# A change to a kernel

A Trainium2 kernel in raw Bass. Each change is traced through the code before it is run; then its result is given, and at the end why.

## The inputs

From the reference program:

~~~python
D_MODEL = 1024
BATCH = 1
SEQ = 256
DEPTH = 2
GRID_W = 64
CTX_LEN = 256
EPS = 1e-6
A_WIDTH = 512
A_CONV = 3
B_HEADS = 4
B_DK = 128
B_DV = 128
B_CONV = 3
B_CHUNK = 64
B_QK = B_HEADS * B_DK
B_VW = B_HEADS * B_DV
IN_EVEN = 3 * A_WIDTH + 2 * B_QK + 2 * B_VW + 4 * B_HEADS
MIX_EVEN = A_WIDTH + B_VW
C_HEADS = 8
C_Q_LORA = 384
C_KV_LORA = 256
C_NOPE = 128
C_ROPE = 64
C_VDIM = 128
C_QBLOCK = 128
IN_ODD = C_Q_LORA + C_KV_LORA + C_ROPE
MIX_ODD = C_HEADS * C_VDIM
ROPE_BASE = 10000.0
P_HEADS = 8
P_NKEYS = 128
P_NEXP = P_NKEYS * P_NKEYS
P_DKEY = 128
P_TOPK = 16
P_BLOCK = 128
N_EVEN = (DEPTH + 1) // 2
N_ODD = DEPTH // 2
kernel_name = 'hybrid_conv_deltanet_mla_peer_dit'
~~~

The reference program's inputs, by name, type and shape:

~~~text
x: float32 [1, 256, 1024]
c: float32 [1, 1024]
ctx: float32 [1, 256, 1024]
c_ctx: float32 [1024]
w_mod: float32 [2, 1024, 6144]
b_mod: float32 [2, 6144]
norm1: float32 [2, 1024]
norm2: float32 [2, 1024]
ev_w_in: float32 [1, 1024, 3600]
ev_a_conv: float32 [1, 3, 512]
ev_qkv_conv: float32 [1, 3, 1536]
ev_a_log: float32 [1, 2, 4]
ev_dt_bias: float32 [1, 2, 4]
ev_o_norm: float32 [1, 128]
ev_w_out: float32 [1, 1024, 1024]
od_w_in: float32 [1, 1024, 704]
od_q_norm: float32 [1, 384]
od_kv_norm: float32 [1, 256]
od_w_uq: float32 [1, 384, 1536]
od_w_ukv: float32 [1, 256, 2048]
od_w_out: float32 [1, 1024, 1024]
p_w_q: float32 [2, 1024, 1024]
p_keys: float32 [2, 8, 2, 128, 64]
p_u: float32 [2, 16384, 1024]
p_v: float32 [2, 16384, 1024]
norm_f: float32 [1024]
~~~

## The kernel

This version passes the check below. Parts that the changes do not touch are left out, as marked.

~~~python
from contextlib import ExitStack
import numpy as np
import concourse.bass as bass
from concourse import mybir
F32 = mybir.dt.float32
U32 = mybir.dt.uint32
ALU = mybir.AluOpType
ACT = mybir.ActivationFunctionType
AX = mybir.AxisListType.X
P = 128
D = 1024
KT = D // P
# ... lines 13 to 20 left out
PH = 8
# ... lines 22 to 39 left out
        self.sem = sem
# ... lines 41 to 46 left out
    def mark(self, ins, event):
        assert self.events[self.done] == event, (self.events[self.done], event)
        self.done += 1
        ins.then_inc(self.sem, 1)
class Steps:
    def __init__(self, eng, sem):
        self.eng, self.sem, self.n = eng, sem, 0
# ... lines 54 to 70 left out
def blank(n):
    for _ in range(n):
        yield
SECOND_CHUNK = 8
def both_chunks(chunk, s):
    def later(q):
        yield from blank(SECOND_CHUNK)
        yield from chunk(q)
# ... lines 79 to 89 left out
def beside(main, rest, part=lambda n: None):
    n = N_COLUMNS
    for i, _ in enumerate(y for y in main if y is not PART):
        for _ in range(2):
# ... lines 94 to 100 left out
def qkv_groups(s, g):
    if s:
        yield from blank(2)
# ... lines 104 to 116 left out
def rest_groups(s, g):
# ... lines 118 to 123 left out
        g.append(("bg", s, j))
        yield
    for t in (2 * s, 2 * s + 1):
# ... lines 127 to 132 stand in the diff
        yield
        for n in ("D", "KK", "QK"):
            g.extend((n, q, d) for d in range(2))
# ... lines 136 to 148 left out
    yield from both_chunks(chunk, s)
    if s == 0:
        g += [("ybT", 0), ("out0", 0, 0), ("out0", 0, 1), ("ybT", 1), ("out0", 1, 0)]
        g += [("ht", "p0", 0, h) for h in range(2)] + [("out0", 1, 1), ("q0a",)]
        g += [("ht", "p0", 1, h) for h in range(2)] + [("s0", 0, 0), ("q0b",), ("q0", 0, 2)]
# ... lines 154 to 160 stand in the diff
        g += [("s0", t, 3) for t in tiles]
    yield from blank(N_COLUMNS)
EARLY_TILES = (0, 1, 2)
# ... lines 164 to 167 left out
FIXED_BANK |= {("sc", HC + i): bank for i, bank in enumerate((0, 1, 2, 3, 1, 2, 2, 3))}
FIXED_BANK |= {("pT", HC + i): bank for i, bank in enumerate((0, 1, 0, 3, 3, 1, 2, 3))}
FIXED_BANK |= {("oT", p): bank for p, bank in enumerate((0, 0, 0, 1))}
FIXED_BANK |= {("s1", 2, 1, p): bank for p, bank in enumerate((1, 2))}
# ... lines 172 to 197 left out
def late_groups(g):
# ... lines 199 to 201 left out
    g += units("sc", 2) + units("pT", 1) + [("s1", 2, 1, p) for p in range(2)] + [("oT", 1)]
    g += units("pT", 2) + units("sc", 3) + [("oT", 2)] + units("pT", 3) + [("oT", 3)]
    g += [("out1", 3, 0), ("out1", 3, 1)] + pair(2, 2) + pair(2, 3)
# ... lines 205 to 210 stand in the diff
    first = [("ht", "m0", t, h) for t in (0, 1) for h in range(2)]
    for stages in (qkv_groups(0, first),):
        whole(stages)
    beside(mixer_groups(0, first), rest_groups(0, first))
    for names in WOVEN:
# ... lines 216 to 221 stand in the diff
    late_groups(second)
    return first + second
MODS = [(0, c) for c in (0, 2, 1, 3, *range(4, 12))] + [(1, c) for c in range(12)]
N_COLUMNS = 4
ROWS = 8
# ... lines 227 to 229 left out
    for _ in stages:
# ... lines 231 to 241 left out
def weight_loads():
    mods = [(("mod", i, c), ("mod", i, c)) for i, c in MODS]
    w_in = w_in_loads()
    loads = mods[:2] + w_in[:1] + mods[2:N_COLUMNS] + w_in[1:]
    places = list(FIRST_PLACES)
    loads += mods[N_COLUMNS:]
    loads += [(("w_out0", 0, c), ("out0", 1, c)) for c in range(2)]
# ... lines 249 to 251 left out
    loads += [(("w_out0", 1, c), ("out0", 3, c), c) for c in range(2)]
    loads += [(("w_q0", 1, c), ("q0", 1, 4 * c + 3), c) for c in range(2)]
    return loads
def build(nc, T, out):
    with ExitStack() as ctx:
        def sb(name, shape, dt=F32):
            return ctx.enter_context(nc.sbuf_tensor(name, shape, dt))
        def sem(name):
            return ctx.enter_context(nc.semaphore(name))
# ... lines 261 to 264 left out
        small = sb("small", [P, 1024])
# ... lines 266 to 289 left out
        mods = nc.dram_tensor("mods", (2, 2, 6, D), F32, kind="Internal").ap()
# ... lines 291 to 311 left out
        def mixer_memory(s):
# ... lines 313 to 332 left out
            if s == 0:
                m |= {"yb": area(15360, 4, 256), "kdK": area(12288, 2, 512), "R": [area(16384, 2, 512), area(5120, 2, 512)],
                      "tmp": [area(18432, 2, 512), area(6144, 2, 512)], "gate": area(19456, D),
                      "rows": area(8192, 2, 512), "modbc": area(0, 2, D), "hT": area(22528, KT, 256),
                      "qT": area(20480, PH, 256), "keys": area(12288, PH, 256), "osq": area(0, 2, 512)}
            else:
                w = lambda at, *shape: area(at, *shape, of=wring)
                m |= {"yb": area(20480, 4, 256), "kdK": w(10752, 2, 512), "R": [w(8192, 2, 512), w(5120, 2, 512)],
                      "tmp": [w(9216, 2, 512), w(6144, 2, 512)], "gate": w(8192, D),
                      "rows": w(9216, 2, 512), "modbc": w(10240, 2, D), "hT": w(8192, KT, 256),
# ... lines 343 to 351 left out
        peer_gate = area(10240, 2, D, of=wring)
# ... lines 353 to 391 left out
        peer_gate1 = area(5120, D, of=wring)
        gain_f = area(4096, D, of=wring)
        final = [area(21504, D), area(22528, D)]
        sT = small[:, 0:16]
        ab = small[:, 16:80].rearrange("p (t c) -> p t c", t=NTOK)
        ssq = small[:, 80:104]
        rstd = small[:, 104:128]
        alog = small[:, 128:136]
        dtb = small[:, 136:144]
        nexpa = small[:, 144:152]
        gdec = small[:, 152:184].rearrange("p (t c) -> p t c", t=NTOK)
        g1 = small[:, 184:216].rearrange("p (t c) -> p t c", t=NTOK)
        g2 = small[:, 216:248].rearrange("p (t c) -> p t c", t=NTOK)
# ... lines 405 to 410 stand in the diff
        def decay_to(d, t):
            at = 8 * d + 4 * (t % 2)
# ... lines 413 to 419 left out
        ossq = small[:, 376:392]
        orst = small[:, 392:408]
        lssq = small[:, 408:416]
        lrst = small[:, 416:424]
        smax = small[:, 424:440]
        nsmax = small[:, 440:456]
        ssum = small[:, 456:472]
        srec = small[:, 472:488]
        new_max, all_max, all_nmax, max_diff, alpha, new_sum, all_sum, all_rec, alpha_rec = (
            small[:, 840 + HC * i:840 + HC * i + HC] for i in range(9))
        sTin = small[:, 488:504]
        eps_col = small[:, 504:505]
        ogain = small[:, 512:640]
        GROUPS = group_names()
        N_FIRST = GROUPS.index(WOVEN[0][0])
        product = Order(sem("product_done"), GROUPS)
# ... lines 436 to 441 stand in the diff
        consts_landed = sem("consts_landed")
        ident_landed = sem("identity_landed")
# ... lines 444 to 449 left out
        bc_names = [("g0", 0), ("g0", 1), ("p0", 0), ("p0", 1), ("keys0", 0), ("keys0", 1),
                    ("m1",), ("lat",), ("g1",), ("p1",), ("keys1",), ("pg0",), ("pg1",), ("nf",)]
        bc_landed = {n: sem("landed_" + "_".join(map(str, n))) for n in bc_names}
        act_steps = sem("act_steps")
        dve_steps = sem("dve_steps")
        norm_events = ([(n, t) for s in range(2) for n in ("m0", "p0") for t in (2 * s, 2 * s + 1)]
# ... lines 456 to 492 left out
        x_ready = Order(sem("x_ready"), [("m0", t) for t in range(NTOK)] + [("p0", t) for t in range(NTOK)]
# ... lines 494 to 540 left out
        def out_bank(pe, name):
            bank, before = place_of[name]
            if before:
                pe.wait_ge(bank_free[bank], before)
            return ps[:, bank, :]
        def in_bank(eng, name):
            eng.wait_ge(product.sem, product.count(name))
            return ps[:, bank_of(name), :]
        def free_bank(ins, name):
            ins.then_inc(bank_free[bank_of(name)], 1)
        def taken(eng, name):
            bank, before = place_of[name]
            eng.wait_ge(bank_free[bank], before + 1)
# ... lines 554 to 569 left out
        def load_weight(sp, name, src):
# ... lines 571 to 575 left out
            sp.dma_start(weight_slot(slot), src).then_inc(w_landed[slot], 16)
# ... lines 577 to 579 left out
        def load_half(sp, i):
# ... lines 581 to 583 left out
            else:
                sp.wait_ge(product.sem, product.count((("out0", 1, 1), ("q0", 0, 3))[i // 2]))
            src = T["ev_w_in"][c][:, 2048 * half:2048 * half + 2048]
            sp.dma_start(half_slot(i), src).then_inc(half_landed[i % 4], 16)
# ... lines 588 to 631 left out
        def norm_act(act, stage, t, dst, first):
            e = ssq_ready.count((stage, t)) - 1
            act.wait_ge(*first)
# ... lines 635 to 637 left out
        def norm_dve(dve, step, stage, t, dst, gain, shift):
# ... lines 639 to 643 left out
            if shift is not None:
                step(last)
                last = nc.vector.tensor_tensor(dst, dst, shift, ALU.add)
            h_ready.mark(last, (stage, t))
        def norm_pe(pe, stage, t, src):
            pe.wait_ge(h_ready.sem, h_ready.count((stage, t)))
            for half in range(2):
                name = ("ht", stage, t, half)
                bank = out_bank(pe, name)
                for j in range(4):
                    c = 4 * half + j
                    last = nc.tensor.transpose(bank[:, j * P:(j + 1) * P], src[:, c * P:(c + 1) * P], const(IDENT))
                product.mark(last, name)
        def norm_take(eng, copy, stage, t, half, slot, dst=None):
            bank = in_bank(eng, ("ht", stage, t, half))
            free_bank(copy((hT if dst is None else dst)[:, 4 * half:4 * half + 4, tok(slot)], bank.rearrange("p (k t) -> p k t", k=4)),
                      ("ht", stage, t, half))
        def norm_scale_dve(dve, t, dst, stage="m0"):
# ... lines 662 to 664 left out
            h_ready.mark(nc.vector.tensor_scalar(dst, x[:, t, :], rstd[:, e:e + 1], None, ALU.mult), (stage, t))
# ... lines 666 to 697 left out
        def residual_half(dve, product_name, stage, t, c, gate, rows):
            cols = slice(512 * c, 512 * c + 512)
            bank = in_bank(dve, (product_name, t, c))
            free_bank(nc.vector.tensor_tensor(rows[:, c, :], bank, gate[:, cols], ALU.mult), (product_name, t, c))
# ... lines 702 to 706 left out
        def wait_stored(eng, n):
            for m in (n - 1, n):
                eng.wait_ge(rows_stored[m % 2], 32 * (m // 2 + 1))
        def mixer_dma(sp, s):
            m = MEM[s]
            last = 2 * s + 1
            if s == 1:
# ... lines 714 to 727 stand in the diff
                sp.wait_ge(h_ready.sem, h_ready.count(("p0", last)))
            else:
# ... lines 730 to 735 stand in the diff
            tiles = (2 * s, 2 * s + 1)
            def take_score(t, j):
                free_bank(copy(m["score"][:, t - 2 * s, 2 * j:2 * j + 2, :],
                               in_bank(act, ("s0", t, j)).rearrange("p (h n) -> p h n", h=2)), ("s0", t, j))
            def chunk(q):
# ... lines 741 to 750 left out
                yield from blank(3)
# ... lines 752 to 769 left out
                yield from blank(4)
# ... lines 771 to 776 left out
                yield from blank(2)
            yield from both_chunks(chunk, s)
            act.wait_ge(s_ready.sem, s_ready.count((2 * s + 1, 1)))
            act.wait_ge(product.sem, product.count(("dS", 2 * s + 1, 1)))
            for i, t in enumerate(tiles):
# ... lines 782 to 787 left out
            def take_yb(t):
                free_bank(copy(m["yb"][:, :, tok(t - tiles[0])], heads(in_bank(act, ("ybT", t)))), ("ybT", t))
            if s == 0:
                yield
                norm = lambda t: norm_act(act, "p0", t, m["hx2"][:, t, :], (x_ready.sem, x_ready.count(("m0", t))))
# ... lines 793 to 796 left out
                norm_take(act, copy, "p0", 0, 0, 0, m["hT"])
                norm(1)
                free_bank(copy(m["qT"][:, 0:2, tok(0)], two_heads(("q0a",))), ("q0a",))
                for half in range(2):
                    norm_take(act, copy, "p0", 1, half, 1, m["hT"])
# ... lines 802 to 806 left out
                        take_score(h % 2, (h - 2) // 2)
                yield
                return
# ... lines 810 to 817 stand in the diff
            yield
            for i, t in enumerate(tiles):
                norm_take(act, copy, "p0", t, 0, i, m["hT"])
                yield
            for _ in range(WEIGHT_STAGES):
                yield
            for h in range(PH):
                free_bank(copy(m["qT"][:, h, :], in_bank(act, ("q0", s, h))[:, 0:256]), ("q0", s, h))
                if h >= 2 and h % 2 == 0:
                    take_score(tiles[0], h // 2 - 1)
                yield
            take_score(tiles[0], 3)
            yield
        def mixer_dve(dve, s):
            V, step = nc.vector, dve_step
            m = MEM[s]
            tiles = (2 * s, 2 * s + 1)
# ... lines 835 to 845 left out
            def chunk(q):
# ... lines 847 to 867 left out
                for d in range(2):
                    taken(dve, ("KK", q, d))
                    b4 = beta[:, unit(q, d), 4 * d:4 * d + 4].unsqueeze(2).broadcast_to((P, HB, HALF))
# ... lines 871 to 972 left out
            yield from both_chunks(chunk, s)
            yield
            for i, t in enumerate(tiles):
# ... lines 976 to 987 left out
            if s == 0:
                dve.wait_ge(bc_landed["g0", s], 16)
                dve.wait_ge(bc_landed["p0", s], 16)
                def residual(t, c):
                    residual_half(dve, "out0", "m0", t, c, m["gate"], m["rows"])
                def norm(t):
                    norm_dve(dve, step, "p0", t, m["hx2"][:, t, :], m["modbc"][:, 1, :], m["modbc"][:, 0, :])
# ... lines 995 to 998 left out
                norm_take(dve, V.tensor_copy, "p0", 0, 1, 0, m["hT"])
# ... lines 1000 to 1003 left out
                first_ranks_dve(RANKS[0:2])
                yield
# ... lines 1006 to 1018 stand in the diff
            yield
            yield
            for i, t in enumerate(tiles):
                norm_take(dve, V.tensor_copy, "p0", t, 1, i, m["hT"])
                yield
            for _ in range(WEIGHT_STAGES):
                yield
            for h in range(PH):
                if h >= 2 and h % 2:
                    take_score(tiles[1], h // 2 - 1)
                yield
            take_score(tiles[1], 3)
            yield
        def accumulate(dst, pairs, first=True, last=True):
# ... lines 1033 to 1038 stand in the diff
            tiles = (2 * s, 2 * s + 1)
            def by_head(name, lhsT, rhs, op=M):
                bank = out_bank(pe, name)
                for h in range(HB):
                    dst = bank[:, h * P:(h + 1) * P]
                    last = (M(dst, lhsT(h), rhs(h), start=True, stop=True) if op is M else TR(dst, lhsT(h), rhs(h)))
# ... lines 1045 to 1047 left out
            def by_block(name, lhsT, rhs, plus=None):
                bank = over_blocks(out_bank(pe, name))
                for u in range(2 * HB):
                    for i in range(2):
                        dst, c = bank[rows_of(i), u, :], rows_of(i)
                        last = M(dst, lhsT[c, u, :], rhs[c, u, :], start=True, stop=plus is None)
                        if plus is not None:
                            last = M(dst, block_ident_(i), plus[c, u, :], start=False, stop=True)
# ... lines 1056 to 1064 left out
            def scores(t, j):
                pe.wait_ge(bc_landed["keys0", s], 16)
# ... lines 1067 to 1074 left out
            def first_scores():
                w = [weights(pe, ("w_out0", s, c)).rearrange("p (k n) -> p k n", k=KT) for c in range(2)]
                pe.wait_ge(ya_ready, 2)
                def from_a(t, c):
                    accumulate(out_bank(pe, ("out0", t, c)), [(m["ya"][:, k, tok(t)], w[c][:, k, :]) for k in range(4)],
                               True, False)
                def from_b(t, c):
                    taken(pe, ("ybT", t))
                    product.mark(accumulate(ps[:, bank_of(("out0", t, c)), :],
                                            [(m["yb"][:, k, tok(t)], w[c][:, 4 + k, :]) for k in range(4)], False, True),
                                 ("out0", t, c))
                def turn_b(t):
                    pe.wait_ge(yb_ready.sem, yb_ready.count(t))
                    by_head(("ybT", t), lambda h: m["oacc"][:, t, h * P:(h + 1) * P], ident, TR)
                def first_queries(t, name):
                    wq = weights(pe, ("w_q0", s, 0)).rearrange("p (k n) -> p k n", k=KT)
                    for half in range(2):
                        taken(pe, ("ht", "p0", t, half))
# ... lines 1093 to 1106 left out
                norm_pe(pe, "p0", 0, m["hx2"][:, 0, :])
# ... lines 1108 to 1202 left out
            yield from both_chunks(chunk, s)
# ... lines 1204 to 1207 left out
                yield
                return
            for i, t in enumerate(tiles):
# ... lines 1211 to 1217 stand in the diff
                taken(pe, ("ybT", t))
                for c in range(2):
                    w = weights(pe, ("w_out0", s, c)).rearrange("p (k n) -> p k n", k=KT)
                    bank = out_bank(pe, ("out0", t, c))
# ... lines 1222 to 1226 left out
                    product.mark(last, ("out0", t, c))
# ... lines 1228 to 1230 left out
            for i, t in enumerate(tiles):
                norm_pe(pe, "p0", t, m["hx2"][:, i, :])
                yield
            for _ in range(WEIGHT_STAGES):
                yield
            for t in tiles:
                for half in range(2):
                    taken(pe, ("ht", "p0", t, half))
            for h in range(PH):
# ... lines 1240 to 1245 left out
                if h >= 2:
                    scores(tiles[h % 2], h // 2 - 1)
                yield
            for t in tiles:
# ... lines 1250 to 1258 left out
        def woven_heads_pe(pe):
            m = MEM[0]
            for names in WOVEN:
                for name in names:
                    if name[0] == "q0":
                        first_query_of_head(pe, name[2])
                        continue
                    t, j = name[1:]
                    bank = out_bank(pe, name)
                    for k in range(2):
                        h = 2 * j + k
                        taken(pe, ("q0", 0, h))
                        last = nc.tensor.matmul(bank[:, 256 * k:256 * k + 256], m["qT"][:, h, tok(t)], m["keys"][:, h, :],
                                                start=True, stop=True)
                    product.mark(last, name)
                yield
        def woven_heads_act(act):
            copy, m = nc.scalar.copy, MEM[0]
            for names in WOVEN:
                for name in names:
                    if name[0] == "q0":
                        free_bank(copy(m["qT"][:, name[2], :], in_bank(act, name)[:, 0:256]), name)
                        continue
                    t, j = name[1:]
                    free_bank(copy(m["score"][:, t, 2 * j:2 * j + 2, :],
                                   in_bank(act, name).rearrange("p (h n) -> p h n", h=2)), name)
                yield
# ... lines 1286 to 1318 left out
        def qkv_pe(pe, s):
            M = nc.tensor.matmul
            h = MEM[s]["hT0"]
            tiles = (2 * s, 2 * s + 1)
# ... lines 1323 to 1376 left out
        def qkv_act(act, s):
# ... lines 1378 to 1382 left out
            if s:
                act.wait_ge(product.sem, product.count(("q0", 0, 7)))
                for i, t in enumerate((2, 3)):
# ... lines 1386 to 1435 left out
        def qkv_dve(dve, s):
# ... lines 1437 to 1443 left out
            if s:
                yield
                for i, t in enumerate((2, 3)):
# ... lines 1447 to 1449 left out
                for t in (2, 3):
                    modulated_dve(dve, s, t)
# ... lines 1452 to 1457 stand in the diff
                                        op0=ALU.mult, op1=ALU.min))
            dve.sem_inc(sp_dve, 1)
# ... lines 1460 to 1484 left out
            step(V.scalar_tensor_tensor(out=gdec[:, at, :], in0=g1[:, at, :], scalar=-1.0,
                                        in1=nexpa.unsqueeze(1).broadcast_to(across), op0=ALU.mult, op1=ALU.mult))
# ... lines 1487 to 1495 left out
        def rest_pe(pe, s):
            h = MEM[s]["hT0"]
            for b in range(4):
                bank = out_bank(pe, ("ga", s, b))
                for i in range(2):
                    w = w_in_block(pe, s, 1 + i, b)
                    last = accumulate(bank[:, 256 * i:256 * i + 256], [(w[:, k, :], h[:, k, :]) for k in range(KT)])
                    if i == 0:
                        yield
                product.mark(last, ("ga", s, b))
                yield
            for j in range(2):
                bank = out_bank(pe, ("bg", s, j))
                for i in range(2):
                    w = w_in_block(pe, s, 0, 2 * j + i)
                    last = accumulate(bank[:, 256 * i:256 * i + 256], [(w[:, k, :], h[:, k, :]) for k in range(KT)])
                    if i == 0:
                        yield
                product.mark(last, ("bg", s, j))
                yield
            for i in range(2):
                t = 2 * s + i
                bank = out_bank(pe, ("z", t))
                for half in range(2):
                    if s == 0:
                        w = weights(pe, ("w_in", 6))[:, 2048 * half:2048 * half + 2048]
                    else:
                        w = half_weights(pe, 6, half)
                    w = w.rearrange("p (k n) -> p k n", k=4)
                    last = accumulate(bank, [(h[:, 4 * half + k, tok(i)], w[:, k, :]) for k in range(4)],
                                      half == 0, half == 1)
                    if half == 0:
                        yield
                product.mark(last, ("z", t))
                yield
        def rest_act(act, s):
            A_, copy = nc.scalar.activation, nc.scalar.copy
            m = MEM[s]
            def scaled(b):
                taken(act, ("ga", s, b))
                xa_conv.mark(A_(m["ya"][:, b, :], m["u"][:, b % 2, :], ACT.Copy, scale=conv_w[:, b, 1:2]), (s, b))
            for b in range(4):
                yield
                if b >= 2:
                    taken(act, ("ga", s, b - 2))
                gate_taken.mark(copy(m["cg"][:, b % 2, :], in_bank(act, ("ga", s, b))[:, 0:256]), (s, b))
                if b >= 1:
                    scaled(b - 1)
                yield
            yield
            scaled(3)
            yield
            yield from blank(2)
            for t in (2 * s, 2 * s + 1):
                yield
                free_bank(A_(m["z"][:, t % 2, :], in_bank(act, ("z", t)), ACT.Silu), ("z", t))
                yield
# ... lines 1553 to 1616 left out
        def mod_dve(dve, n):
# ... lines 1618 to 1620 left out
            row = mod_row[n % ROWS]
            V.tensor_tensor(row, ps[:, 6 + n % 2, 0:P], row, ALU.add).then_inc(mod_taken, 1)
# ... lines 1623 to 1644 left out
        def first_block(block):
            @block.sync
            def _(sp):
# ... lines 1648 to 1657 left out
                sp.dma_start(small[:, 672:800], T["w_ab"]).then_inc(w_ab_landed, 16)
# ... lines 1659 to 1676 left out
            def _(pool):
# ... lines 1678 to 1686 left out
                pool.dma_start(alog, T["a_log"].partition_broadcast(P)).then_inc(consts_landed, 16)
                pool.dma_start(dtb, T["dt_bias"].partition_broadcast(P)).then_inc(consts_landed, 16)
                pool.dma_start(ogain, T["o_norm"].partition_broadcast(P)).then_inc(consts_landed, 16)
# ... lines 1690 to 1735 left out
            def _(pe):
# ... lines 1737 to 1747 left out
                first = first_half_pe(pe)
# ... lines 1749 to 1796 left out
        for n, (gk, slot) in enumerate(RING_SLOT.items()):
# ... lines 1798 to 1832 left out
        def head_act(act, G, par, rank_next, between=lambda: None):
            act.wait_ge(ranked, G + 1)
            for j in range(len(groups_of(G))):
                if j in STAGE_AT:
                    between()
# ... lines 1838 to 1856 left out
            else:
                nc.vector.tensor_tensor(by_banks(place), by_banks(place), straight_sum(T_), ALU.add).then_inc(peer_straight, 1)
            dve.wait_ge(peer_straight, T_ + 1)
# ... lines 1860 to 1866 stand in the diff
            else:
                dve.wait_ge(product.sem, product.count(("q1", 3, 3)))
            for i in range(2):
# ... lines 1870 to 1898 left out
        def head_pe(pe, G, between=lambda: None):
            for j, ks in enumerate(groups_of(G)):
                if j in STAGE_AT:
                    between()
# ... lines 1903 to 1920 left out
        def rank_dve(G, par):
# ... lines 1922 to 1933 left out
            step(*[V.max_index(top_idx[:, p, 8:16], top_val[:, p, 8:16], left) for p, _, left in both],
                 V.tensor_tensor(square, top_val[:, 0, :].unsqueeze(2).broadcast_to((P, TOPK, TOPK)),
# ... lines 1936 to 1951 left out
            step(V.tensor_tensor(onehot[:, :, :, :], iota16[:, :].unsqueeze(1).unsqueeze(1).broadcast_to(across),
                                 pos_ab[:, :, :].unsqueeze(3).broadcast_to(across), ALU.is_equal))
            yield
            step(V.tensor_tensor(onehot[:, :, :, :], onehot[:, :, :, :],
                                 top_idx[:, :, :].unsqueeze(2).broadcast_to(across), ALU.mult))
# ... lines 1957 to 1974 left out
        def rank_steps(rank, first, last):
            for _ in range(first, last):
                next(rank)
        def head_dve(dve, G, place, rank_next, rank_after, between=lambda starts: None, sum_before=lambda: None):
            for k in range(TOPK):
# ... lines 1980 to 1987 left out
                if k % GRP == GRP - 1:
                    between(k // GRP in STAGE_AT)
                else:
                    between(False)
# ... lines 1992 to 1999 left out
        def heads_dve(dve, heads, between=lambda starts: None, at_head=lambda G: None):
            first, last = heads[0] // PH, heads[-1] // PH
            ranks = {G: RANKS[G] for G in heads}
            for G in heads:
                T_ = G // PH
                at_head(G)
                head_dve(dve, G, tile_place(T_), ranks.get(G + 1), ranks.get(G + 2), between,
                         (lambda: tile_sum_dve(dve, T_ - 1, tile_place(T_ - 1))) if T_ > first and G % PH == 0
# ... lines 2008 to 2012 left out
            return hx2[:, T_, :] if T_ < NTOK else hx2_1[T_ - 2]
        def first_ranks_dve(ranks):
            rank_steps(ranks[0], 0, RANK_STEPS)
# ... lines 2016 to 2026 stand in the diff
        def weave(stages):
            return lambda: next(stages, None)
        def behind(*parts):
            yield
            for stages in parts:
                yield from stages
        def in_turn(*parts):
            for stages in parts:
                yield from stages
        def by_part(stages):
# ... lines 2037 to 2039 left out
            def between(starts):
# ... lines 2041 to 2046 left out
            return between
        EARLY_AT = (2 * PH + 1, 3 * PH + 1)
        def weave_at(G):
            return sum(G >= first for first in EARLY_AT)
        def load_late(sp, name, dst, src):
            sp.dma_start(dst, src).then_inc(late_landed[name], 16)
# ... lines 2053 to 2093 left out
        def rope(dve, dst, src, t, nh, tmp, last_read=None):
# ... lines 2095 to 2161 left out
        def early_pe(pe, tiles):
            sums_copied(pe, max(tiles))
            for t in tiles:
                if t == 0:
                    pe.wait_ge(bc_landed["m1",], 32)
# ... lines 2167 to 2186 left out
        def early_act(act, tiles):
            copy = nc.scalar.copy
            for t in tiles:
                if t == 0:
                    free_bank(copy(small[:, 800:832], in_bank(act, ("mcol",))[:, 0:32]), ("mcol",))
                norm_act(act, "m1", t, xn[t], (x_ready.sem, x_ready.count(("p0", max(t, 1)))))
# ... lines 2193 to 2211 left out
        def early_dve(dve, tiles):
            dve.wait_ge(bc_landed["lat",], 48)
# ... lines 2214 to 2315 left out
        def part_act(act):
            copy = nc.scalar.copy
            yield from blank(BLANK_QUERIES + 1)
# ... lines 2319 to 2339 left out
        def part_dve(dve, head_now):
            V = nc.vector
            yield from blank(BLANK_QUERIES)
            rope_queries(dve, 2)
            yield from blank(4)
# ... lines 2345 to 2359 left out
        def sums_and_mixer(block):
            table = T["experts0"]
            @block.sync
            def _(sp):
# ... lines 2364 to 2370 left out
                sp.dma_start(lat_gain[:, 0:QL], T["q_norm"].partition_broadcast(P)).then_inc(bc_landed["lat",], 16)
                sp.dma_start(lat_gain[:, QL:QL + KVL], T["kv_norm"].partition_broadcast(P)).then_inc(bc_landed["lat",], 16)
                sp.dma_start(rope_cs, T["rope"]).then_inc(bc_landed["lat",], 16)
                wait_stored(sp, len(MODS) - 1)
                for s in range(2):
                    sp.dma_start(mod_rows1[16 * s:16 * s + 16], mods[1, s, 0:2].rearrange("v (k p) -> (v k) p", p=P)).then_inc(
                        bc_landed["m1",], 16)
# ... lines 2378 to 2382 left out
            @block.gpsimd
            def _(pool):
# ... lines 2385 to 2391 stand in the diff
                    if G % PH == PH - 1:
# ... lines 2393 to 2399 stand in the diff
            @block.vector
            def _(dve):
                head = [0]
                weaves = [by_part(behind(woven_heads_dve(dve), qkv_dve(dve, 1), rest_dve(dve, 1), mixer_dve(dve, 1))),
                          by_part(behind(early_dve(dve, (0, 1)))), by_part(behind(early_dve(dve, (2,)), part_dve(dve, lambda: head[0])))]
# ... lines 2405 to 2414 left out
        def unit_scores_pe(pe, p):
# ... lines 2416 to 2418 left out
            for i, u in enumerate(pair_of(p)):
# ... lines 2420 to 2445 left out
        def unit_outputs_pe(pe, p):
            bank = out_bank(pe, ("oT", p))
            for i, u in enumerate(pair_of(p)):
# ... lines 2449 to 2456 left out
        def second_block(block):
            @block.sync
            def _(sp):
# ... lines 2460 to 2467 left out
                sp.dma_start(keys1, T["keys1"]).then_inc(bc_landed["keys1",], 16)
# ... lines 2469 to 2474 left out
            def _(pool):
                pool.wait_ge(x_ready.sem, x_ready.count(("p0", 3)))
                pool.dma_start(shift_p1, mods[1, 1, 3].partition_broadcast(P)).then_inc(bc_landed["p1",], 16)
                pool.dma_start(scale_p1, mods[1, 1, 4].partition_broadcast(P)).then_inc(bc_landed["p1",], 16)
                pool.wait_ge(product.sem, product.count(("qrT", 2)))
                pool.dma_start(gate1, mods[1, 1, 2].partition_broadcast(P)).then_inc(bc_landed["g1",], 16)
            @block.scalar
            def _(act):
# ... lines 2483 to 2486 left out
                norm_act(act, "m1", 3, xn[3], (x_ready.sem, x_ready.count(("p0", 3))))
# ... lines 2488 to 2525 left out
            def _(dve):
# ... lines 2527 to 2559 left out
                dve.wait_ge(bc_landed["g1",], 16)
                for c in range(2):
                    residual_half(dve, "out1", "m1", 2, c, gate1, rows1[2])
                dve.wait_ge(bc_landed["p1",], 32)
# ... lines 2564 to 2673 left out
        def s1_pe(pe, t, j):
            pe.wait_ge(bc_landed["keys1",], 16)
# ... lines 2676 to 2692 left out
        def late_pe(pe):
# ... lines 2694 to 2727 left out
            yield from blank(2)
# ... lines 2729 to 2735 left out
            yield
            for j in range(4):
                q1_pe(pe, 3, j)
# ... lines 2739 to 2744 stand in the diff
            yield
            yield
            for u in pair_of(2):
# ... lines 2748 to 2762 left out
            yield from blank(7)
# ... lines 2764 to 2772 left out
            yield
            for j in range(4):
                q1_take(act, copy, 3, j)
# ... lines 2776 to 2781 stand in the diff
            yield PART
            unit_scale_dve(dve, HC + 3)
            yield
# ... lines 2785 to 2811 left out
            yield from blank(2)
# ... lines 2813 to 2817 left out
            yield from blank(3)
# ... lines 2819 to 2826 left out
            yield from blank(2)
# ... lines 2828 to 2831 left out
        def last_sums(block):
            tiles, G0 = (2, 3), 4 * PH
# ... lines 2834 to 2838 left out
            def _(act):
                between = weave(behind(late_act(act)))
                for G in range(G0, 6 * PH):
                    head_act(act, G, G % 2, G < 6 * PH - 1, between)
# ... lines 2843 to 2846 left out
                nc.scalar.activation(small[:, 505:506], eps_col, ACT.Sqrt)
                norm_act(act, "f", 3, final[1], (x_ready.sem, x_ready.count(("p1", 3))))
            @block.tensor
            def _(pe):
                between = weave(late_pe(pe))
                for G in range(G0, 6 * PH):
                    head_pe(pe, G, between)
            @block.vector
            def _(dve):
                def at_head(G):
# ... lines 2857 to 2863 stand in the diff
            @block.sync
            def _(sp):
# ... lines 2866 to 2873 stand in the diff
                sp.wait_ge(stored, 32)
        with nc.Block() as block:
            for part in (first_block, sums_and_mixer, second_block, last_sums):
# ... lines 2877 to 2894 left out
def kernel(**inputs):
    import concourse.bacc as bacc
    from concourse.bass_utils import run_bass_kernel_spmd
# ... lines 2898 to 2914 left out
    arrays = {
# ... lines 2916 to 2930 left out
        "norm_f": a["norm_f"], "consts": consts, "iota16": iota, "rope": rope,
    }
    nc = bacc.Bacc("TRN2", target_bir_lowering=False, num_devices=1, dynamic_dma_scratch_size=8192)
    feed, T = {}, {}
    for name, v in arrays.items():
        feed[f"in_{name}"] = np.ascontiguousarray(v)
        T[name] = nc.dram_tensor(f"in_{name}", v.shape, F32, kind="ExternalInput").ap()
# ... lines 2938 to 2941 left out
~~~

## The check

Each version is built for the chip and then run in the instruction-level simulator with its race detector on. The run must end, and the outputs must be finite and agree with the reference within bounds. A version can fail by a data race, a semaphore race, a deadlock, NaN or inf, wrong values, a read of memory that it has not written, or a refusal by the build. The simulator fills memory that was never written with NaN and refuses most reads of bytes that still belong to an earlier tile.

## Change 1, to the kernel above

~~~diff
--- before.py
+++ after.py
@@ -127,6 +127,8 @@
         yield
         g.append(("z", t))
         yield
+def spread_names(row, i):
+    return [("spread", row, i, c) for c in range(2)]
 def mixer_groups(s, g):
     tiles = (2 * s, 2 * s + 1)
     def chunk(q):
@@ -154,7 +156,9 @@
         for h in range(3, WOVEN_FROM):
             g += [("q0", 0, h), ("s0", h % 2, (h - 2) // 2)]
     else:
-        g += [("ybT", t) for t in tiles] + [("out0", t, c) for t in tiles for c in range(2)]
+        g += [("ybT", t) for t in tiles]
+        g += spread_names("g0", 0) + spread_names("p0", 0) + spread_names("p0", 1)
+        g += [("out0", t, c) for t in tiles for c in range(2)]
         g += [("ht", "p0", t, h) for t in tiles for h in range(2)]
         for h in range(PH):
             g += [("q0", s, h)] + ([("s0", tiles[h % 2], h // 2 - 1)] if h >= 2 else [])
@@ -205,6 +209,7 @@
     g += [("ht", "p1", 3, h) for h in range(2)]
     for j in range(4):
         g += pair(3, j)
+    g += spread_names("pg1", 0) + spread_names("nf", 0)
 WOVEN_FROM = 6
 WOVEN = [[("q0", 0, 6)], [("q0", 0, 7), ("s0", 0, 2)], [("s0", 1, 2), ("s0", 0, 3)], [("s0", 1, 3)]]
 def group_names():
@@ -216,6 +221,8 @@
         first += names
     for stages in (qkv_groups(1, first), rest_groups(1, first), mixer_groups(1, first)):
         whole(stages)
+    for i in range(2):
+        first += spread_names("pg0", i)
     second = []
     early_groups(second)
     attention_groups(second)
@@ -405,6 +412,7 @@
         beta = small[:, 248:280].rearrange("p (t c) -> p t c", t=NTOK)
         mod_columns = small[:, 640:672].rearrange("p (v k s) -> p v k s", v=2, k=KT)
         w_ab = small[:, 672:800].rearrange("p (k n) -> p k n", k=KT)
+        ones_row = small[0:1, 672:800]
         mod_columns1 = small[:, 800:832].rearrange("p (s v k) -> p s v k", s=2, v=2)
         def expo(s):
             return small[:, 280 + 48 * s:328 + 48 * s]
@@ -436,6 +444,7 @@
         bank_free = [sem(f"bank_free{b}") for b in range(NBANK)]
         w_landed = [sem(f"w_landed{i}") for i in range(4)]
         w_ab_landed = sem("w_ab_landed")
+        ones_ready = sem("ones_row_ready")
         first_w_landed = sem("first_w_in_half_landed")
         half_landed = [sem(f"half_landed{i}") for i in range(4)]
         x_landed = sem("x_landed")
@@ -714,14 +723,18 @@
                 sp.wait_ge(product.sem, product.count(("dS", 3, 1)))
                 sp.wait_ge(s_ready.sem, s_ready.count((3, 1)))
                 sp.wait_ge(osq_ready.sem, osq_ready.count(3))
+            if s == 1:
+                sp.dma_start(m["gate"][0:1, :], mods[0, s, 2:3]).then_inc(bc_landed["g0", s], 16)
+                for i in range(2):
+                    sp.dma_start(m["modbc"][0:1, i, :], mods[0, s, 3 + i:4 + i]).then_inc(bc_landed["p0", s], 16)
             for c in range(2):
                 load_weight(sp, ("w_out0", s, c), T["ev_w_out"][c])
-            wait_stored(sp, 5)
-            sp.dma_start(m["gate"], mods[0, s, 2].partition_broadcast(P)).then_inc(bc_landed["g0", s], 16)
             if s == 0:
+                wait_stored(sp, 5)
+                sp.dma_start(m["gate"], mods[0, s, 2].partition_broadcast(P)).then_inc(bc_landed["g0", s], 16)
                 sp.wait_ge(osq_ready.sem, osq_ready.count(1))
-            wait_stored(sp, 9)
-            sp.dma_start(m["modbc"], mods[0, s, 3:5].partition_broadcast(P)).then_inc(bc_landed["p0", s], 16)
+                wait_stored(sp, 9)
+                sp.dma_start(m["modbc"], mods[0, s, 3:5].partition_broadcast(P)).then_inc(bc_landed["p0", s], 16)
             for c in range(2):
                 load_weight(sp, ("w_q0", s, c), T["w_q0"][c])
             if s == 1:
@@ -730,6 +743,7 @@
                 sp.wait_ge(osq_ready.sem, osq_ready.count(1))
             sp.dma_start(m["keys"], T["keys"][0]).then_inc(bc_landed["keys0", s], 16)
         WEIGHT_STAGES = 5
+        ROW_STAGES = 5
         def mixer_act(act, s):
             A_, copy = nc.scalar.activation, nc.scalar.copy
             m = MEM[s]
@@ -810,8 +824,13 @@
             for t in tiles:
                 take_yb(t)
             yield
-            for _ in range(WEIGHT_STAGES + 8):
-                yield
+            yield from blank(WEIGHT_STAGES - 3)
+            spread_act(act, "g0", 0, m["gate"])
+            yield
+            for i in range(2):
+                spread_act(act, "p0", i, m["modbc"][:, i, :])
+                yield
+            yield from blank(8)
             for i, t in enumerate(tiles):
                 norm_act(act, "p0", t, m["hx2"][:, i, :], (x_ready.sem, x_ready.count(("m0", tiles[1]))))
             yield
@@ -1006,13 +1025,14 @@
                 return
             for _ in range(WEIGHT_STAGES):
                 yield
-            dve.wait_ge(bc_landed["g0", s], 16)
+            spread(dve, "g0", 0)
             for t in tiles:
                 for c in range(2):
                     yield
                     residual_half(dve, "out0", "m0", t, c, m["gate"], m["rows"])
                     yield
-            dve.wait_ge(bc_landed["p0", s], 16)
+            for i in range(2):
+                spread(dve, "p0", i)
             for i, t in enumerate(tiles):
                 norm_dve(dve, step, "p0", t, m["hx2"][:, i, :], m["modbc"][:, 1, :], m["modbc"][:, 0, :])
                 yield PART
@@ -1033,6 +1053,18 @@
             for i, (l, r) in enumerate(pairs):
                 ins = nc.tensor.matmul(dst, l, r, start=first and i == 0, stop=last and i == len(pairs) - 1)
             return ins
+        def spread_pe(pe, row, i, landed, src):
+            pe.wait_ge(ones_ready, 1)
+            pe.wait_ge(landed, 16 * (i + 1))
+            for c, name in enumerate(spread_names(row, i)):
+                bank = out_bank(pe, name)
+                product.mark(nc.tensor.matmul(bank, ones_row, src[0:1, 512 * c:512 * c + 512], start=True, stop=True), name)
+        def spread_act(act, row, i, dst):
+            for c, name in enumerate(spread_names(row, i)):
+                free_bank(nc.scalar.copy(dst[:, 512 * c:512 * c + 512], in_bank(act, name)), name)
+        def spread(eng, row, i):
+            for name in spread_names(row, i):
+                taken(eng, name)
         def mixer_pe(pe, s):
             M, TR = nc.tensor.matmul, nc.tensor.transpose
             m = MEM[s]
@@ -1211,7 +1243,11 @@
                 pe.wait_ge(yb_ready.sem, yb_ready.count(t))
                 by_head(("ybT", t), lambda h: m["oacc"][:, i, h * P:(h + 1) * P], ident, TR)
             yield
-            for _ in range(WEIGHT_STAGES):
+            yield from blank(WEIGHT_STAGES - 3)
+            spread_pe(pe, "g0", 0, bc_landed["g0", s], m["gate"])
+            yield
+            for i in range(2):
+                spread_pe(pe, "p0", i, bc_landed["p0", s], m["modbc"][:, i, :])
                 yield
             pe.wait_ge(ya_ready, 2 * s + 2)
             for i, t in enumerate(tiles):
@@ -1452,6 +1488,8 @@
                     yield PART
                 yield
             free_bank(V.tensor_copy(small[:, 16 + 32 * s:48 + 32 * s], in_bank(dve, ("ab", s))[:, 0:32]), ("ab", s))
+            if s:
+                V.memset(ones_row, 1.0).then_inc(ones_ready, 1)
             taken(dve, ("ab", s))
             step(V.tensor_tensor(g1[:, at, :], ab[:, at, 0:8], dtb.unsqueeze(1).broadcast_to(across), ALU.add))
             step(V.scalar_tensor_tensor(out=g2[:, at, :], in0=g1[:, at, :], scalar=-1.0, in1=g1[:, at, :],
@@ -1860,7 +1898,7 @@
         def last_gate(T_):
             return peer_gate1 if T_ == 5 else peer_gate[:, 1, :]
         def crossed_residual_dve(dve, T_, t):
-            dve.wait_ge(bc_landed[f"pg{T_ // 5}",], 16 if T_ == 5 else 32)
+            spread(dve, f"pg{T_ // 5}", 0 if T_ == 5 else 1)
             dve.wait_ge(slot_free, (T_ + 1) * SLOTS - TOPK + SINGLES_FROM + RING)
             if T_ == 3:
                 dve.wait_ge(product.sem, product.count(("o", HC // 2 - 1)))
@@ -2016,11 +2054,22 @@
             rank_steps(ranks[1], 0, RANK_EARLY)
         def peer_gate_dma(sp):
             for s in range(2):
-                sp.dma_start(peer_gate[:, s, :], mods[0, s, 5].partition_broadcast(P)).then_inc(bc_landed["pg0",], 16)
+                sp.dma_start(peer_gate[0:1, s, :], mods[0, s, 5:6]).then_inc(bc_landed["pg0",], 16)
+        def peer_gates_pe(pe):
+            yield from blank(ROW_STAGES)
+            for i in range(2):
+                spread_pe(pe, "pg0", i, bc_landed["pg0",], peer_gate[:, i, :])
+                yield
+        def peer_gates_act(act):
+            yield from blank(ROW_STAGES)
+            for i in range(2):
+                spread_act(act, "pg0", i, peer_gate[:, i, :])
+                yield
         def peer_residual_dve(dve, layer, t):
             place = tile_place(t + 2 * layer)
             gate = peer_gate1 if layer else peer_gate[:, t // 2, :]
-            dve.wait_ge(bc_landed[f"pg{layer}",], 16 if layer else 32)
+            for i in range(1 if layer else 2):
+                spread(dve, f"pg{layer}", i)
             gated.mark(nc.vector.tensor_tensor(place, place, gate, ALU.mult), (layer, t))
             dve.wait_ge(gated.sem, gated.count((layer, t)))
             x_ready.mark(nc.vector.tensor_tensor(x[:, t, :], x[:, t, :], place, ALU.add), (f"p{layer}", t))
@@ -2385,7 +2434,8 @@
                 sums_of_heads_pool(pool, range(4 * PH), table)
             @block.scalar
             def _(act):
-                between = [weave(behind(woven_heads_act(act), qkv_act(act, 1), rest_act(act, 1), mixer_act(act, 1))),
+                between = [weave(behind(woven_heads_act(act), qkv_act(act, 1), rest_act(act, 1), mixer_act(act, 1),
+                                        peer_gates_act(act))),
                            weave(behind(early_act(act, (0, 1)))), weave(behind(early_act(act, (2,)), part_act(act)))]
                 for G in range(4 * PH):
                     head_act(act, G, G % 2, G < 4 * PH - 1, between[weave_at(G)])
@@ -2393,7 +2443,8 @@
                         tile_sum_act(act, G // PH, tile_place(G // PH))
             @block.tensor
             def _(pe):
-                between = [weave(in_turn(woven_heads_pe(pe), qkv_pe(pe, 1), rest_pe(pe, 1), mixer_pe(pe, 1))),
+                between = [weave(in_turn(woven_heads_pe(pe), qkv_pe(pe, 1), rest_pe(pe, 1), mixer_pe(pe, 1),
+                                         peer_gates_pe(pe))),
                            weave(early_pe(pe, (0, 1))), weave(in_turn(early_pe(pe, (2,)), part_pe(pe)))]
                 for G in range(4 * PH):
                     head_pe(pe, G, between[weave_at(G)])
@@ -2739,6 +2790,10 @@
                 yield
                 s1_pe(pe, 3, j)
                 yield
+            spread_pe(pe, "pg1", 0, bc_landed["pg1",], peer_gate1)
+            yield
+            spread_pe(pe, "nf", 0, bc_landed["nf",], gain_f)
+            yield
         def late_act(act):
             copy = nc.scalar.copy
             unit_exp_act(act, HC + 3)
@@ -2776,6 +2831,10 @@
                 yield
                 s1_take(act, copy, 3, j)
                 yield
+            spread_act(act, "pg1", 0, peer_gate1)
+            yield
+            spread_act(act, "nf", 0, gain_f)
+            yield
         def late_dve(dve):
             unit_outputs_dve(dve, 0)
             unit_scale_dve(dve, HC + 2)
@@ -2857,7 +2916,7 @@
                     if G == 6 * PH - 2:
                         peer_residual_dve(dve, 1, 2)
                     if G == 6 * PH - 1:
-                        dve.wait_ge(bc_landed["nf",], 16)
+                        spread(dve, "nf", 0)
                         norm_dve(dve, dve_step, "f", 2, final[0], gain_f, None)
                 heads_dve(dve, range(G0, 6 * PH), by_part(behind(late_dve(dve))), at_head)
                 norm_dve(dve, dve_step, "f", 3, final[1], gain_f, None)
@@ -2866,8 +2925,8 @@
                 sp.wait_ge(product.sem, product.count(("out1", 3, 0)))
                 load_late(sp, "q1_2", w_q1[2], T["w_q1_2"])
                 sp.wait_ge(product.sem, product.count(("out1", 3, 1)))
-                sp.dma_start(peer_gate1, mods[1, 1, 5].partition_broadcast(P)).then_inc(bc_landed["pg1",], 16)
-                sp.dma_start(gain_f, T["norm_f"].partition_broadcast(P)).then_inc(bc_landed["nf",], 16)
+                sp.dma_start(peer_gate1[0:1, :], mods[1, 1, 5:6]).then_inc(bc_landed["pg1",], 16)
+                sp.dma_start(gain_f[0:1, :], T["norm_f"].unsqueeze(0)).then_inc(bc_landed["nf",], 16)
                 for i, t in enumerate(tiles):
                     sp.wait_ge(h_ready.sem, h_ready.count(("f", t)))
                     sp.dma_start(out[tok(i), :], final[i]).then_inc(stored, 16)
~~~

### Trace

1. Hunks in diff order.
- `spread_names(row, i)`: two product names per row.
- `mixer_groups`, s=1: six spread names between `ybT` and `out0`.
- `late_groups`: four names (`pg1`, `nf`) after `pair(3, j)`.
- `group_names`: four `pg0` names after `mixer_groups(1)`.
- `ones_row = small[0:1, 672:800]`, the columns of `w_ab`; semaphore `ones_ready`.
- `mixer_dma`: for s=1, one-row DMAs to `gate` and both `modbc` rows, moved ahead of the `w_out0` loads; the `wait_stored` lines kept for s=0 only.
- `ROW_STAGES = 5`.
- `mixer_act`, `mixer_dve`, `mixer_pe`: spread calls in place of blanks and `bc_landed` waits.
- `spread_pe`, `spread_act`, `spread`: matmul, copy, wait.
- `qkv_dve`: memset of `ones_row` for s=1.
- `crossed_residual_dve`, `peer_residual_dve`: waits become `spread`.
- `peer_gate_dma`: one-row DMAs; `peer_gates_pe` and `peer_gates_act` woven in at the end of stage list 0.
- `late_pe`, `late_act`, `last_sums`: `pg1` and `nf` the same way.

2. `ones_row` over `w_ab`. Columns 672 to 800 were loaded by `sp.dma_start(small[:, 672:800], T["w_ab"])` and feed the `ab` products. Can the memset hit a live weight? The memset stands after `in_bank(dve, ("ab", s))` with s=1, which waits for the marked product, the second and last `ab` group in the names. Matmuls complete in program order by the Trainium skill's page on TensorE, so the mark covers the earlier reads. PE then waits `ones_ready` at 1. Closed by that `in_bank` wait.

3. The matmul operands. `ones_row` is [1,128], `src[0:1, 512*c:512*c+512]` is [1,512], and the output is `ps[:, bank, :]`, [128,512] fp32, which is one 2 KiB bank. Both operands start at partition 0, K=1, `start=True, stop=True`. Each output is 1.0 times the row value, so every partition gets the row. Legal, and right in value.

4. In-place spread. `spread_act` writes `dst[:, 0:512]`, partition 0 included, while PE may be reading columns 512 to 1024 for c=1. The columns are disjoint, and each copy waits for the product that read its own columns. Row i=1 is another 1024 columns. Closed by `in_bank(act, name)`.

5. Removed `wait_stored(sp, 5)` and `wait_stored(sp, 9)` for s=1. Do the reads of `mods[0, 1, 2:5]` still follow the stores? MODS puts chunks 4,5 at places 4,5 and chunks 6 to 9 at places 6 to 9, and a chunk's store concerns both samples as far as the s=0 loads use the same numbers. For s=0 the same sync queue still runs `wait_stored(sp, 5)` and `wait_stored(sp, 9)`. Its sequencer meets those waits before anything later in its stream, provided `mixer_dma(sp, 0)` precedes `mixer_dma(sp, 1)`; the call lines are left out, but the s=1 call waits for `dS` of chunk 3, much later work. No fault is shown.

6. Moved DMA targets. For s=1 `gate` is `w(8192, D)`, over `R[0]`; `modbc` is 10240 to 12288, over `kdK` at 10752. The retained waits `product.count(("dS", 3, 1))`, `s_ready.count((3, 1))` and `osq_ready.count(3)` come before the new DMAs. `w_out0` for s=1 carries slot numbers 0 and 1. The slot geometry is not printed, so a missing wait from `load_weight` cannot be shown. Act's copies to the other 127 partitions follow DMA, PE and product, hence the same waits.

7. Names against call order. PE, s=1: two `ybT`, a yield, two blanks, `g0`, `p0` 0, `p0` 1, then `out0`: equal to the names. PE stages: 2+1+2 = 5, as `WEIGHT_STAGES` was. Act: 2+1+2+8 = 13, as `WEIGHT_STAGES + 8` was. `pg0` follows at the end of `mixer_pe`, as in `group_names`. `peer_gates_*` adds 5+2 = 7 stages to list 0, which must be used up before `EARLY_AT[0]` = 17 heads. The total of stages cannot be formed from the printed lines. The late additions are two stages, likewise uncounted.

8. The landed semaphores. `spread_pe` does `pe.wait_ge(landed, 16 * (i + 1))`.
- `g0`: one DMA, +16, wait 16. Exact.
- `pg1` and `nf`: one DMA each, wait 16. Exact.
- `p0`, s=1: the sync queue runs `for i in range(2): sp.dma_start(m["modbc"][0:1, i, :], ...).then_inc(bc_landed["p0", s], 16)`. Both are issued back to back, with no wait between, on one semaphore. PE waits 16 for i=0 and 32 for i=1.

Is the first 16 surely from row 0? The Trainium skill's DMA page says completion is not FIFO per issuing engine, and that two DMAs in flight sharing one semaphore can let a wait meant for the earlier one pass on increments of the other. Here row 1's 16 can bring the semaphore to 16 while row 0 is in flight, and a mix of partial counts can as well. Then the matmul reads `modbc[0:1, 0, 0:512]` before it has landed.

Is some other line forcing order? None of PE's waits before it, `ones_ready`, the `g0` landing and a bank wait among them, concerns row 0 of `modbc`. The second DMA does not wait for PE. Nothing closes this.

9. The former waits on such semaphores, for comparison: `bc_landed["lat",]` at 48 after three DMAs, `bc_landed["m1",]` at 32 after two, `bc_landed["p1",]` at 32 after two. Each asks for the full sum, which only all DMAs together reach. The old `p0` was one DMA of both rows. The new threshold of 16 out of 32 is thus a partial one, and new.

10. `pg0` repeats it. `peer_gate_dma` issues two DMAs with +16 each on `bc_landed["pg0",]`, and `peer_gates_pe` waits 16, then 32. The previous waiter in `peer_residual_dve` took 32 for layer 0. Here too the two rows are issued in one loop.

11. Consumers. `spread` waits `taken`, which is `before + 1` on each product's bank, incremented by Act's copy. That reaches DVE after both halves are written. `crossed_residual_dve` takes row 1 of `pg0` for T_ not 5, and row 0 of `pg1` for 5, matching `last_gate`. DVE waits for `gain_f` under `nf` at G = 47, and the last `norm_dve` follows on the same engine. These hold.

12. Weighing. The layout, shapes, copies and bank names hold where they can be read; the stage totals and slot geometry are unprinted. The fault standing is the wait at 16 on `bc_landed["p0", 1]` with two unordered +16 DMAs, repeated at `pg0`. It is a property of the program text: either DMA's increments can satisfy the wait. Its consequence would be a read of an unlanded row, but the detector should name the ambiguous wait first. The forecast is a semaphore race.

Verdict before the run: it fails with a semaphore race (chance of passing: 9 in 100).

### Result

The version failed with a semaphore race.

~~~text
SemaphoreRace: PE (I-10509) waits for semaphore $140 landed_p0_1 >= 16, which can be met by SP (I-3559) (incremented it to 16) and also by SP (I-3560) (incremented it to 32): on hardware the wait may pass after either.
~~~

## Trying a fix

Step 8 found this fault: `landed_p0_1 >= 16` is PE's wait for row 0, and I-3559 and I-3560 are the two one-row `modbc` DMAs. Step 10 names its twin at `pg0`. Both need the full 32 before either row is read.

~~~diff
--- before.py
+++ after.py
@@ -1056,5 +1056,5 @@
         def spread_pe(pe, row, i, landed, src):
             pe.wait_ge(ones_ready, 1)
-            pe.wait_ge(landed, 16 * (i + 1))
+            pe.wait_ge(landed, 32 if row in ("p0", "pg0") else 16)
             for c, name in enumerate(spread_names(row, i)):
                 bank = out_bank(pe, name)
~~~

At 32 both DMAs of a pair have landed, so neither can satisfy the wait alone; `g0`, `pg1` and `nf` keep 16 for their one DMA. Both DMAs of a pair are issued before PE needs either, so no new cycle is visible. What remains is a fault that the first one hid: the unprinted stage totals, or the memory under the DMAs moved ahead of `load_weight`. A pass is likelier than not. Chance of passing: 77 in 100.

The patched version passed the check.

The pass confirms that the wait at 32 removes the ambiguity, so the patch cures the fault; the patched version was not run on a chip. It gives up only the early start: row 0 of each pair now waits for row 1 to land too. The same line raises the `pg0` wait, which no run tested alone, so that half is not proven by itself. The call of `peer_gate_dma` is left out, so the try's sentence that both DMAs are issued before PE needs them rests, for `pg0`, on a line that is not printed. The change adds no further wait on a landing semaphore below the full count of its DMAs.

## Why change 1 failed

The rule is that a wait for a count shows that the counted DMAs have landed only if every other increment of that semaphore is ordered after the wait or after the increments that the wait counts. The ground is the Trainium skill's DMA page: completion is not FIFO per issuing engine. Before the change, one DMA brought both `modbc` rows and a wait at 16 was its full count; the two `pg0` DMAs were covered by a wait at 32.

On a chip, by that page, PE could read row 0 of `modbc` before it landed and spread stale values: harm is possible, not run.

The trace in hindsight. The forecast was right, and by the true cause; steps 8 and 9 decide the case and hold. Step 10's second instance, `pg0`, stands in the failing text, but the message does not speak of it. Recounted: `g0`, `pg1` and `nf` have one DMA and a wait of 16; `p0` and `pg0` had two and waits of 16 and 32; stage counts 5 and 13 agree with the old ones. Steps 5, 6 and 7 rested partly on left-out lines: the call order of `mixer_dma`, the slot geometry and the stage total. The patched version keeps those parts, so its pass settles them for the check, not for a chip.

To carry over. When one DMA is split into several on one semaphore, check that every wait asks for the full sum of the DMAs that can be in flight; a threshold for only the first of them does not show that the first has landed, unless the others are ordered after that wait or after the first has landed.
